# A change to a kernel

A Trainium2 kernel in raw Bass. Each change is traced through the code before it is run; then its result is given, and at the end why.

## The inputs

From the reference program:

~~~python
D_MODEL = 1024
BATCH = 1
SEQ = 256
DEPTH = 1
DEC_BATCH = 8
DEC_SEQ = 4
PAST_LEN = 2048
PAGE_SIZE = 128
RW_HEADS = 8
RW_HEAD_DIM = 64
RW_WIDTH = RW_HEADS * RW_HEAD_DIM
DECAY_LORA = 64
ICLR_LORA = 64
GATE_LORA = 128
RW_PROJ = 3 * RW_WIDTH + DECAY_LORA + ICLR_LORA + GATE_LORA
GN_EPS = 64e-5
CONV_WIDTH = D_MODEL - RW_WIDTH
CONV_GROUPS = 8
CONV_K = 31
LN_EPS = 1e-5
MIX_WIDTH = RW_WIDTH + CONV_WIDTH
IN_PROJ = RW_PROJ + 2 * CONV_WIDTH
N_MEM = 256
X_HEADS = 4
X_HEAD_DIM = D_MODEL // X_HEADS
ATTN_SCALE = X_HEAD_DIM ** -0.5
N_EXPERTS = 32
TOP_K = 4
D_EXPERT = D_MODEL
SWIGLU_LIMIT = 7.0
SWIGLU_ALPHA = 1.702
NORM_EPS = 1e-5
kernel_name = "hybrid_rwkv7_conformer_memxattn_moe_step"
~~~

The reference program's inputs, by name, type and shape:

~~~text
x_prompt: float32 [1, 256, 1024]
x_sample: float32 [8, 4, 1024]
mem_prompt: float32 [1, 256, 1024]
state_shift: float32 [1, 8, 1792]
state_wkv: float32 [1, 8, 8, 64, 64]
state_conv: float32 [1, 8, 30, 512]
cache_mem_k: float32 [1, 8, 256, 4, 256]
cache_mem_v: float32 [1, 8, 256, 4, 256]
g_mix: float32 [1, 1024]
w_in: float32 [1, 1024, 2816]
mu_shift: float32 [1, 1792]
w0: float32 [1, 512]
w_decay_up: float32 [1, 64, 512]
a0: float32 [1, 512]
w_iclr_up: float32 [1, 64, 512]
w_glora_up: float32 [1, 128, 512]
k_k: float32 [1, 512]
k_a: float32 [1, 512]
r_k: float32 [1, 8, 64]
gn_g: float32 [1, 512]
gn_b: float32 [1, 512]
dw_w: float32 [1, 31, 512]
dw_b: float32 [1, 512]
cln_g: float32 [1, 512]
cln_b: float32 [1, 512]
w_out: float32 [1, 1024, 1024]
g_xattn: float32 [1, 1024]
g_mem: float32 [1, 1024]
w_q: float32 [1, 1024, 1024]
w_mk: float32 [1, 1024, 1024]
w_mv: float32 [1, 1024, 1024]
w_o: float32 [1, 1024, 1024]
g_moe: float32 [1, 1024]
w_router: float32 [1, 1024, 32]
b_router: float32 [1, 32]
w_moe_gate: float32 [1, 32, 1024, 1024]
b_moe_gate: float32 [1, 32, 1024]
w_moe_up: float32 [1, 32, 1024, 1024]
b_moe_up: float32 [1, 32, 1024]
w_moe_down: float32 [1, 32, 1024, 1024]
b_moe_down: float32 [1, 32, 1024]
g_final: float32 [1024]
~~~

## The kernel

This version passes the check below. Parts that the changes do not touch are left out, as marked.

~~~python
from contextlib import ExitStack
import concourse.bass as bass
from concourse import mybir
F32 = mybir.dt.float32
I32 = mybir.dt.int32
ALU = mybir.AluOpType
ACT = mybir.ActivationFunctionType
AX = mybir.AxisListType
P = 128
D = 1024
KT = D // P
SEQ = 256
NB, NT = 8, 4
TOK = SEQ + NB * NT
TT = 3
NE, TOPK = 32, 4
CAP = 64
ROUNDS = -(-TOK // CAP)
PAIRS = NE // 2
SLOTS = 6
RW = 14
CT = 4
TAPS = 31
PEXT = 1 + SEQ + NB * (1 + NT)
EXT = TAPS - 1 + SEQ + NB * (TAPS - 1 + NT)
CH = 64
NC = 5
TW = NC * CH
MEM = 256
XH = 4
KAPPA = 0.6065306597126334
LEVELS = (2, 4, 8, 16, 32)
W_IN_ORDER = (12, 13, 4, 5, 6, 7, 0, 1, 2, 3, 8, 9, 10, 11, 14, 18, 15, 19, 16, 20, 17, 21)
VEC = dict(g_mix=0, g_mem=8, g_x=16, g_moe=24, mu=32, w0=46, a0=50, k_k=54, k_a=58, r_k=62, gn_g=66, gn_b=70,
           dw_b=74, cln_g=78, cln_b=82, dw_w=86)
VECW = 86 + CT * TAPS
CONST = dict(ident=(0, 128), ones=(128, 128), before=(256, 128), mean64=(384, 128), iota=(512, 64), istack=(576, 64),
             causal=(640, 128), causal_s=(768, 128), levels=(896, 6 * 64), of_sample=(1280, 8), not_sample=(1288, 8),
             valid=(1296, 3))
CONSTW = 1300
FRONT = ([("w_in", n, n % 2) for n in range(6)] + [("w_mk", n, n) for n in range(2)] + [("w_mv", n, n) for n in range(2)]
# ... lines 42 to 44 left out
FIRST_SLOT = 2
FRONT_FILLS = [sum(f[2] == i for f in FRONT) for i in range(SLOTS)]
def front_fill(name, part):
    at = [f[:2] for f in FRONT].index((name, part))
    slot = FRONT[at][2]
    return slot, sum(f[2] == slot for f in FRONT[:at])
def build(nc, A, O):
    with ExitStack() as ctx:
        def sb(name, shape, dt=F32):
            return ctx.enter_context(nc.sbuf_tensor(name, shape, dt))
        def sem(name):
            return ctx.enter_context(nc.semaphore(name))
        def part(base, at, *dims):
            n = 1
            for d in dims:
                n *= d
            a = base[:, at:at + n]
            names = "abcd"[:len(dims)]
            if len(dims) == 1:
                return a
            return a.rearrange(f"p ({' '.join(names)}) -> p {' '.join(names)}", **dict(zip(names, dims)))
        SLOT = 4 * D
        ring = sb("ring", [P, SLOTS * SLOT])
        scratch = ring[:, 2 * SLOT:]
        arena = sb("arena", [P, 23224])
        xT = sb("xT", [P, KT, TT * P])
# ... lines 71 to 73 left out
        def C(name):
            at, n = CONST[name]
            return const[:, at:at + n]
        def V(name, c=0):
            return vec[:, VEC[name] + c:VEC[name] + c + 1]
        ident, ones, mean64, istack = C("ident"), C("ones"), C("mean64"), C("istack")
        mexp = sb("mexp", [P, 1])
        rs = sb("rs", [P, TOK])
        PC = sb("PC", [P, CT, NC - 1])
        PCs = sb("PCs", [P, CT, NB])
# ... lines 84 to 86 left out
        hT = part(arena, 0, KT, TOK)
        memT = part(arena, 2304, KT, MEM)
        QB = part(arena, 0, NC, CT, 3 * CH)
        memK = part(arena, 4352, KT, MEM)
        memV = part(arena, 6400, 2, D)
        mix = part(arena, 8448, KT, TOK)
# ... lines 93 to 96 left out
        tmp = part(arena, 15544, CT, TW)
        tmp2 = part(arena, 16824, CT, TW)
        QK = part(arena, 12984, NC, CT, 3 * CH)
        Vtok = part(arena, 16824, NC, CT, CH)
        gate = part(arena, 18104, CT, TW)
        QR = part(arena, 19384, CT, NC, 3 * CH)
# ... lines 103 to 109 left out
        osam = part(arena, 17080, MEM)
        ssam = part(arena, 10752, NB, MEM)
        ssamT = part(arena, 2304, 2 * NB, P)
        x_tok = part(arena, 0, TT, D)
        h_tok = part(arena, 3072, TT, D)
        g_row = arena[:, 6144:7168]
        gf_row = arena[:, 7168:8192]
# ... lines 117 to 142 left out
        need = arena[:, 19844:19847]
        esum = arena[:, 19847:19850]
        ntop = arena[:, 19850:19853]
        ssq = arena[:, 19853:19856]
        rstd = ssq
# ... lines 148 to 150 left out
        before, iota, valid = C("before"), C("iota"), C("valid")
# ... lines 152 to 162 left out
        QS = part(scratch, 0, CT, CH)
        LT = part(scratch, 2560, NC, CT, P)
        X = part(scratch, 5120, NC, CT, P)
        XT = part(scratch, 7680, NC, CT, P)
# ... lines 167 to 173 left out
        WY = part(scratch, 16128, CT, CH)
# ... lines 175 to 178 left out
        t2 = part(scratch, 11520, CT, TW)
        ps = ctx.enter_context(nc.psum_tensor("ps", [P, 8, 512], F32))
        psX = ps[:, 0:2, :].rearrange("p b f -> p (b f)")
        psY = ps[:, 2:4, :].rearrange("p b f -> p (b f)")
        psG, psU, psD, psT = (ps[:, b, :] for b in (4, 5, 6, 7))
        psP = [psX, psY]
        NAMES = """sum_ps x_in const_in mem_in lora_in shift_ld ext_ld state_ld sq_done ms_done rstd h_done mem_h
            pool_i p_ps p_out z_done convgate u_done tl lora_ps sw_done a_done g_done kk_done scan cumex exps pc_done
            mk_ps mk_out mv_ps mv_out prep mix_b v_ps v_out cm_ps cm_out tok_ps tok_out lt_copied x0t x0_ps x0_out
            m_ready z_ps z_out xz_ps x_add xt_ps xt_out ws_ps ws_out u_ps u_out ys_ps s_out y_out st_ps s0_out
# ... lines 189 to 191 left out
            small_in xt_done xt_out2 ssq_done xg_done logit_ps max_done exp_done mask_done pos_ps
            comb_done combT_ps combT_out ydown_ps route_ready h_ready
            pick_ready disp_done xe_ready one_ready gate_done g_ready sig_ready up_done wpickT_done gT_ready hid_ready hT_done hT_ready
            ye_ready scat_done y_added fin_ssq out_ready out_sent round_pos pool_c dve_m""".split()
        S = {n: sem(n) for n in NAMES}
        slot_in = [sem(f"slot_in{i}") for i in range(SLOTS)]
        slot_free = [sem(f"slot_free{i}") for i in range(SLOTS)]
        block = ctx.enter_context(nc.Block())
        def counted(eng):
            n = {}
            def tell(name, ins, wait=True):
                ins.then_inc(S[name], 1)
                n[name] = n.get(name, 0) + 1
                if wait:
                    eng.wait_ge(S[name], n[name])
            return tell
        class Chain:
            def __init__(self, eng, s, base=0):
                self.eng, self.s, self.base, self.n = eng, s, base, 0
            def __call__(self, ins):
                ins.then_inc(self.s, 1)
                self.n += 1
                self.eng.wait_ge(self.s, self.base + self.n)
        @block.sync
        def _(sp):
# ... lines 217 to 221 left out
            def fill(name, n, *waits):
                i, _ = front_fill(name, n)
                for s, v in waits:
                    sp.wait_ge(S[s], v)
                src = A[name][n]
                dst = part(ring, i * SLOT, src.shape[1])
                sp.dma_start(dst, src).then_inc(slot_in[i], 16)
# ... lines 229 to 265 left out
            MATRICES = ((A["w_gate"], 0), (A["w_up"], 0), (A["w_gate"], 1), (A["w_down"], 0), (A["w_up"], 1), (A["w_down"], 1))
            last_front = [("wo_ps", 4), ("wo_ps", 8)] + [("sv_ps", n + 1) for n in range(4)]
            def experts(q, s, first):
                for n, (w, p) in enumerate(MATRICES):
                    for c in range(2):
                        i = (FIRST_SLOT + 2 * n + c) % SLOTS
                        if first and n < 3:
                            sem_, val = last_front[i]
                            sp.wait_ge(S[sem_], val)
                        else:
                            sp.wait_ge(slot_free[i], 2 * s + n // 3)
                        src = w[bass.ds(2 * q + p, 1), c * 512:(c + 1) * 512, :]
                        sp.dma_start(part(ring, i * SLOT, 4, D), src.rearrange("a (k p) f -> p (a k) f", p=P)).then_inc(slot_in[i], 16)
# ... lines 279 to 294 left out
        def rounds(eng, n, step_fn, before_round=None):
            with eng.Fori(0, ROUNDS) as r:
                with eng.If(n > r * CAP):
                    if before_round:
                        before_round(r)
                    with eng.Fori(0, PAIRS) as q:
                        step_fn(r, q, r * PAIRS + q)
        @block.gpsimd
        def _(pool):
            g = nc.gpsimd
            tell = counted(pool)
            tell("pool_i", g.memset(mexp[:, :], -0.5))
            tell("pool_i", g.memset(pext[:, :, 0:1], 0.0), False)
            tell("pool_i", g.memset(z[:, :, TOK:TW], 0.0), False)
            tell("pool_i", g.memset(ext[:, :, 0:TAPS - 1], 0.0), False)
            tell("pool_i", g.memset(rmask, 1.0))
            tell("pool_i", g.memset(rmask[:, :, 0:SEQ].rearrange("p c (n t) -> p c n t", t=CH)[:, :, :, 0:1], 0.0), False)
            tell("pool_i", g.memset(rmask[:, :, SEQ:TW].rearrange("p c (n t) -> p c n t", t=NT)[:, :, :, 0:1], 0.0), False)
            pool.wait_ge(S["shift_ld"], 16)
            tell("pool_i", g.tensor_copy(pext[:, :, 1 + SEQ:].rearrange("p c (b t) -> p c b t", b=NB)[:, :, :, 0:1],
                                         shift_in.unsqueeze(3)))
            def rsqrt(buf, need, done):
                pool.wait_ge(*need)
                tell(done, g.tensor_tensor(buf, buf, mexp[:, 0:1].broadcast_to(list(buf.shape)), ALU.pow))
            rsqrt(rs[:, :], (S["ms_done"], 1), "rstd")
            rsqrt(rs[:, 0:MEM], (S["ms_done"], 2), "rstd")
            pool.wait_ge(S["p_out"], 2 * RW)
            tell("pool_i", g.tensor_copy(shift_out[:, :, 0:1], pext[:, :, SEQ:SEQ + 1]), False)
            tell("pool_i", g.tensor_copy(shift_out[:, :, 1:].unsqueeze(3),
                                         pext[:, :, 1 + SEQ:].rearrange("p c (b t) -> p c b t", b=NB)[:, :, :, NT:NT + 1]))
            pool.dma_start(O["shift"], shift_out[:, :, :]).then_inc(S["conv_sent"], 16)
            rsqrt(tmp, (S["ms_done"], 3), "rstd")
            pool.wait_ge(S["exps"], 1)
            tell("pc_done", g.tensor_copy(PC[:, :, :].unsqueeze(3),
                                          Pm.rearrange("p c (n t) -> p c n t", t=CH)[:, :, 0:NC - 1, CH - 1:CH]), False)
            tell("pc_done", g.tensor_copy(PCs[:, :, :].unsqueeze(3),
                                          Pm[:, :, SEQ:TOK].rearrange("p c (n t) -> p c n t", t=NT)[:, :, :, NT - 1:NT]))
            pool.wait_ge(S["u_done"], 2 * CT)
            for c in range(CT):
                pool.dma_start(O["conv"][:, c, 0, :], ext[:, c, SEQ:SEQ + TAPS - 1]).then_inc(S["conv_sent"], 16)
# ... lines 335 to 350 left out
            pool.wait_ge(S["mk_out"], 8)
            pool.dma_start(O["mem_k"], memK).then_inc(S["osent"], 16)
            pool.wait_ge(S["mv_out"], 4)
            pool.dma_start(O["mem_v"], memV).then_inc(S["osent"], 16)
            pool.wait_ge(S["s0_out"], NC - 1)
            pool.dma_start(O["state_p"], S0T).then_inc(S["state_sent"], 16)
            pool.wait_ge(S["snew"], 2)
            pool.dma_start(O["state_s"], S0s).then_inc(S["osent"], 16)
            rsqrt(t2[:, :, 0:TOK], (S["ms_done"], 4), "rstd")
            rsqrt(rs[:, :], (S["ms_done"], 5), "rstd")
            rsqrt(rs[:, :], (S["ms_done"], 6), "rstd")
            pool.wait_ge(S["xres2"], KT)
            g.memset(zero, 1.0)
            g.memset(pos[:, :, NE:NE + 2], -1.0)
            tell("pool_c", g.memset(comb[:, :, NE:NE + 2], 0.0), False)
            for n in range(2):
                rsqrt(ssq, (S["ms_done"], n + 7), "rstd")
        @block.tensor
        def _(pe):
            readers = {}
            def take(*banks):
                for b in banks:
                    for s, v in readers.pop(b, []):
                        pe.wait_ge(S[s], v)
            def mm(out, lhsT, rhs, start=True, stop=True):
                return nc.tensor.matmul(out, lhsT, rhs, start=start, stop=stop)
            def linear(name, n, src, width, banks, done, first, reader, tiles=4):
                i, f = front_fill(name, n)
                pe.wait_ge(slot_in[i], 16 * (f + 1))
                for m in range(tiles):
                    b = banks[(first + m) % len(banks)]
                    take(b)
                    w = part(ring, i * SLOT, KT, 128 * tiles)
                    for k in range(KT):
                        last = mm(ps[:, b, 0:width], w[:, k, m * P:(m + 1) * P], src[:, k, 0:width], k == 0, k == KT - 1)
                    last.then_inc(S[done], 1)
                    readers[b] = [reader(first + m)]
            pe.wait_ge(S["const_in"], 32)
            for n, (src, w) in enumerate(((mix, TOK), (part(arena, 4352, KT, MEM), MEM))):
                pe.wait_ge(S["sq_done"], n + 1)
                for k in range(KT):
                    last = mm(ps[:, n, 0:w], ones, src[:, k, :], k == 0, k == KT - 1)
                last.then_inc(S["sum_ps"], 1)
                readers[n] = [("ms_done", n + 1)]
            pe.wait_ge(S["h_done"], KT)
            def p_reader(i):
                c = W_IN_ORDER[i]
                if c < RW:
                    return "p_out", 2 * (i + 1)
                return "u_done", 2 * ((i - RW) // 2 + 1)
# ... lines 401 to 410 left out
            for c in range(CT):
# ... lines 412 to 414 left out
                readers[4 + c] = [("a_done", c + 1)]
            pe.wait_ge(S["sq_done"], 3)
            for c in range(CT):
                take(4 + c)
                last = mm(ps[:, 4 + c, 0:TW], mean64, tmp[:, c, :])
                readers[4 + c] = [("ms_done", 3)]
            last.then_inc(S["sum_ps"], 1)
            pe.wait_ge(S["mem_h"], KT)
            for n in range(2):
                linear("w_mk", n, memT, MEM, range(4), "mk_ps", 4 * n, lambda m: ("mk_out", m + 1))
# ... lines 425 to 440 left out
            H = [slice(0, CH), slice(CH, P)]
# ... lines 442 to 515 left out
            INV = NC + (len(LEVELS) - 1) * (NC - 1)
# ... lines 517 to 520 left out
            def heads(f):
                for c in range(CT):
                    for h, o in enumerate(H):
                        last = f(c, h, o)
                return last
            for n in range(NC - 1):
                pe.wait_ge(S["s0_out"], n) if n else pe.wait_ge(S["lt_copied"], 3)
                def w_part(c, h, o):
                    mm(ps[o, 0, c * CH:(c + 1) * CH], QR[o, c, n, 0:CH], S0T[o, c, :], True, False)
                    return mm(ps[o, 0, c * CH:(c + 1) * CH], QK[o, n, c, 0:CH], Vtok[o, n, c, :], False, True)
# ... lines 531 to 536 left out
                def y_part(c, h, o):
                    out = ps[o, 2, c * P:(c + 1) * P]
                    mm(out, S0T[o, c, :], QR[o, c, n, CH:3 * CH], True, False)
                    mm(out, Vtok[o, n, c, :], QK[o, n, c, CH:3 * CH], False, False)
                    return mm(out, Usb[o, c, :], QB[o, n, c, CH:3 * CH], False, True)
# ... lines 542 to 546 left out
            R = [slice(0, NB * NT), slice(CH, CH + NB * NT)]
# ... lines 548 to 559 left out
            def ys_part(c, h, o):
                out = ps[o, 2, c * 32:(c + 1) * 32]
                r = R[h]
                mm(out, Vtok[r, n, c, :], QK[r, n, c, CH:CH + 32], True, False)
                return mm(out, Usb[r, c, :], QB[r, n, c, CH:CH + 32], False, True)
# ... lines 565 to 597 left out
            for n in range(2):
                linear("w_out", n, mix, TOK, range(8), "wout_ps", 4 * n, lambda m: ("xres", m + 1))
            pe.wait_ge(S["sq_done"], 6)
            take(0)
            for k in range(KT):
                last = mm(ps[:, 0, 0:TOK], ones, mix[:, k, :], k == 0, k == KT - 1)
            last.then_inc(S["sum_ps"], 1)
            readers[0] = [("ms_done", 6)]
            pe.wait_ge(S["h_done"], 2 * KT)
            for n in range(2):
                linear("w_q", n, hT, TOK, range(8), "q_ps", 4 * n, lambda m: ("q_out", m + 1))
# ... lines 609 to 716 left out
                def in_xe(p):
                    return lambda k: xe[:, k, p, :]
                def in_hT(k):
                    return hexT[:, k % 4, k // 4, :]
                def turn_hid(st):
                    pe.wait_ge(S["hid_ready"], st + 1)
                    for j in range(4):
                        last = nc.tensor.transpose(psT[:, j * P:(j + 1) * P], hid[:, j * P:(j + 1) * P], ident)
                    last.then_inc(S["hT_done"], 1)
                    pe.wait_ge(S["hT_ready"], st + 1)
                def scatter(p):
                    pe.wait_ge(S["ye_ready"], 2 * s + p + 1)
                    for j in range(TT):
                        t = 3 * p + j
                        if t >= 2:
                            pe.wait_ge(S["y_added"], 6 * s + 3 + t - 1)
                        for h in range(2):
                            last = nc.tensor.matmul(psP[t % 2][:, h * 512:(h + 1) * 512],
                                                    gT[CAP * h:CAP * h + CAP, p, j * P:(j + 1) * P],
                                                    ye[CAP * h:CAP * h + CAP, :], start=True, stop=True)
                        last.then_inc(S["scat_done"], 1)
# ... lines 738 to 766 left out
        def _(act):
            a = nc.scalar
            tell = counted(act)
            def copy(out, in_, scale=1.0):
                return a.activation(out, in_, ACT.Copy, scale=scale)
            act.wait_ge(S["x_in"], 16)
            tell("sq_done", a.activation(mix, xT[:, :, 0:TOK], ACT.Square))
            act.wait_ge(S["mem_in"], 16)
            tell("sq_done", a.activation(part(arena, 4352, KT, MEM), memT, ACT.Square))
            act.wait_ge(S["pool_i"], 8)
            for i, c in enumerate(W_IN_ORDER[:RW]):
                act.wait_ge(S["p_ps"], i + 1)
                tell("p_out", copy(pext[:, c, 1:1 + SEQ], ps[:, i % 8, 0:SEQ]), False)
# ... lines 780 to 785 left out
            for j in range(CT):
                act.wait_ge(S["p_ps"], RW + 2 * j + 2)
                if j >= 2:
                    act.wait_ge(S["u_done"], 2 * (j - 1))
                tell("convgate", a.activation(tmp2[:, j % 2, 0:TOK], ps[:, (RW + 2 * j + 1) % 8, 0:TOK], ACT.Sigmoid), False)
            for c in range(CT):
                act.wait_ge(S["lora_ps"], c + 1)
                if c == 0:
                    act.wait_ge(S["const_in"], 32)
                tell("sw_done", a.activation(sw[:, c, :], ps[:, c, 0:TW], ACT.Sigmoid, bias=V("w0", c)), False)
            for c in range(CT):
# ... lines 797 to 800 left out
                tell("g_done", copy(gate[:, c, :], ps[:, c, 0:TW]), False)
            act.wait_ge(S["kk_done"], 1)
            tell("sq_done", a.activation(tmp, kk, ACT.Square), False)
            act.wait_ge(S["scan"], 1)
            tell("exps", a.activation(Pm, cum, ACT.Exp, scale=-KAPPA), False)
            tell("exps", a.activation(Pinv, cum, ACT.Exp, scale=KAPPA), False)
            act.wait_ge(S["cumex"], 1)
# ... lines 808 to 843 left out
                tell("ws_out", copy(Wsb.rearrange("p c i -> p (c i)"), ps[:, 0, 0:256]), False)
            act.wait_ge(S["yc"], 1)
            tell("sq_done", a.activation(t1[:, :, 0:TOK], yT[:, :, 0:TOK], ACT.Square), False)
            act.wait_ge(S["cc"], 1)
            act.wait_ge(S["sum_ps"], 6)
            tell("sq_done", a.activation(t1[:, :, 0:TOK], mix[:, CT:, :], ACT.Square), False)
            act.wait_ge(S["cnorm"], CT)
            act.wait_ge(S["sum_ps"], 8)
            tell("csig", a.activation(t1[:, :, 0:TOK], mix[:, CT:, :], ACT.Sigmoid), False)
            act.wait_ge(S["xres"], KT)
            tell("sq_done", a.activation(mix, xT[:, :, 0:TOK], ACT.Square), False)
            for m in range(KT):
                act.wait_ge(S["q_ps"], m + 1)
                tell("q_out", copy(q[:, m, :], ps[:, m, 0:TOK]), False)
            act.wait_ge(S["s_max"], 1)
# ... lines 859 to 880 left out
            for j in range(TT):
                nc.scalar.activation(h_tok[:, j, :], x_tok[:, j, :], ACT.Square,
                                     accum_out=ssq[:, j:j + 1]).then_inc(S["ssq_done"], 1)
            act.wait_ge(S["max_done"], 1)
            for j in range(TT):
                nc.scalar.activation(comb[:, j, 0:NE], logit[:, j, :], ACT.Exp, bias=ntop[:, j:j + 1]).then_inc(S["exp_done"], 1)
            act.wait_ge(S["combT_ps"], 1)
            nc.scalar.activation(combT[:, :], psU[0:NE, 0:TT * P], ACT.Copy).then_inc(S["combT_out"], 1)
            act.wait_ge(S["route_ready"], 1)
            n = act.value_load(load_i[0:1, 0:1], min_val=0, max_val=TOK)
            def step(r, q, s):
# ... lines 892 to 895 left out
                for p in range(2):
# ... lines 897 to 901 left out
                    act.wait_ge(slot_free[(FIRST_SLOT + 1 + 4 * p) % SLOTS], 2 * s + 2)
                    nc.scalar.activation(ye, psD, ACT.Copy).then_inc(S["ye_ready"], 1)
            rounds(act, n, step)
            act.wait_ge(S["fin_ssq"], 1)
            for j in range(TT):
                nc.scalar.activation(h_tok[:, j, :], y[:, j, :], ACT.Square,
                                     accum_out=ssq[:, j:j + 1]).then_inc(S["ssq_done"], 1)
        @block.vector
        def _(dve):
            v = nc.vector
            tell = counted(dve)
            def tt(out, x, y, op):
                return v.tensor_tensor(out, x, y, op)
            def stt(out, x, s, y, o0, o1):
                return v.scalar_tensor_tensor(out, x, s, y, o0, o1)
            def link(ins):
                tell("dve_c", ins)
            MUL, ADD, SUB = ALU.mult, ALU.add, ALU.subtract
            dve.wait_ge(S["const_in"], 32)
            dve.wait_ge(S["x_in"], 16)
            def norm(n, sums, src, out, w, g, bank, done):
                dve.wait_ge(S["sum_ps"], sums)
                tell("ms_done", v.tensor_scalar(rs[:, 0:w], ps[:, bank, 0:w], 1.0 / D, 1e-5, MUL, ADD))
                dve.wait_ge(S["rstd"], n)
                for k in range(KT):
                    tell(done, stt(out[:, k, 0:w], src[:, k, 0:w], V(g, k), rs[:, 0:w], MUL, MUL), False)
            norm(1, 1, xT, hT, TOK, "g_mix", 0, "h_done")
            dve.wait_ge(S["h_done"], KT)
            norm(2, 2, memT, memT, MEM, "g_mem", 1, "mem_h")
            def shift(lo, hi):
                pe3 = pext[:, lo:hi, 1 + SEQ:].rearrange("p c (b t) -> p c b t", b=NB)
                tell("dve_c", tt(z[:, lo:hi, 0:SEQ], pext[:, lo:hi, 0:SEQ], pext[:, lo:hi, 1:1 + SEQ], SUB), False)
                link(tt(z[:, lo:hi, SEQ:TOK].rearrange("p c (b t) -> p c b t", b=NB), pe3[:, :, :, 0:NT], pe3[:, :, :, 1:], SUB))
                for c in range(lo, hi):
                    stt(z[:, c, 0:SEQ], z[:, c, 0:SEQ], V("mu", c), pext[:, c, 1:1 + SEQ], MUL, ADD)
                    zs = z[:, c, SEQ:TOK].rearrange("p (b t) -> p b t", b=NB)
                    last = stt(zs, zs, V("mu", c), pe3[:, c - lo, :, 1:], MUL, ADD)
                tell("z_done", last)
# ... lines 940 to 959 left out
            flat = "p c t -> p (c t)"
            tell("scan", v.tensor_tensor_scan(cum.rearrange(flat), rmask.rearrange(flat), sw.rearrange(flat), 0.0, MUL, ADD))
            tell("cumex", tt(sw, cum, sw, SUB))
            dve.wait_ge(S["sum_ps"], 3)
            tell("ms_done", v.tensor_scalar(tmp, ps[:, 4:8, 0:TW], 64.0, 1e-24, MUL, ALU.max))
            dve.wait_ge(S["a_done"], CT)
            for c in range(CT):
                last = v.tensor_scalar(kmod[:, c, :], iclr[:, c, :], 1.0, V("k_a", c), SUB, MUL)
            link(last)
            link(stt(kmod, kmod, 1.0, z[:, 4:8, :], ADD, MUL))
            dve.wait_ge(S["rstd"], 3)
            link(tt(kk, kk, tmp, MUL))
            dve.wait_ge(S["exps"], 3)
            QRv = QR.rearrange("p c n t -> p (c n) t")
            cn = "p c (n t) -> p (c n) t"
            dve.wait_ge(S["lora_ps"], 3 * CT)
            dve.wait_ge(S["pool_i"], 10)
            tt(iclr, kk, iclr, MUL)
            stt(QRv[:, :, 0:CH], kk.rearrange(cn, t=CH), -1.0, Pex.rearrange(cn, t=CH), MUL, MUL)
            tt(QRv[:, :, CH:P], z[:, 0:4, :].rearrange(cn, t=CH), Pm.rearrange(cn, t=CH), MUL)
# ... lines 980 to 986 left out
            def conv(lo, hi):
                for k in range(lo, hi):
                    for c in range(CT):
                        w = V("dw_w", c * TAPS + k)
                        xp = ext[:, c, k:k + SEQ]
                        xs = ext[:, c, TAPS - 1 + SEQ:].rearrange("p (b t) -> p b t", b=NB)[:, :, k:k + NT]
                        yp = mix[:, CT + c, 0:SEQ]
                        ys = mix[:, CT + c, SEQ:TOK].rearrange("p (b t) -> p b t", b=NB)
                        if k == 0:
                            v.tensor_scalar(yp, xp, w, V("dw_b", c), MUL, ADD)
                            last = v.tensor_scalar(ys, xs, w, V("dw_b", c), MUL, ADD)
                        else:
                            dve.wait_ge(S["conv"], CT * (k - 1) + c + 1)
                            stt(yp, xp, w, yp, MUL, ADD)
                            last = stt(ys, xs, w, ys, MUL, ADD)
                        last.then_inc(S["conv"], 1)
            dve.wait_ge(S["pool_i"], 8)
            conv(0, 10)
            for n in range(NC):
                keep = C("causal" if n < NC - 1 else "causal_s").unsqueeze(1).broadcast_to([P, CT, P])
# ... lines 1007 to 1009 left out
            def level(l):
                return C("levels")[:, l * 64:(l + 1) * 64].unsqueeze(1).broadcast_to([P, 2 * CT, 64])
# ... lines 1012 to 1071 left out
            y0 = yT[:, :, 0:TOK]
            dve.wait_ge(S["sum_ps"], 5)
            tell("yc", tt(y0, y0, ps[:, 0:4, 0:TOK], SUB))
            dve.wait_ge(S["sum_ps"], 6)
            tell("ms_done", v.tensor_scalar(t2[:, :, 0:TOK], ps[:, 4:8, 0:TOK], 64e-5, None, ADD))
            rsb = rs[:, :].unsqueeze(1).broadcast_to([P, CT, TOK])
            cv = mix[:, CT:, :]
            dve.wait_ge(S["sum_ps"], 7)
            link(v.tensor_scalar(rs[:, :], ps[:, 0, 0:TOK], 1.0 / (CT * P), None, MUL))
            tell("cc", tt(cv, cv, rsb, SUB))
            dve.wait_ge(S["rstd"], 4)
            link(tt(y0, y0, t2[:, :, 0:TOK], MUL))
            for c in range(CT):
                last = v.tensor_scalar(y0[:, c, :], y0[:, c, :], V("gn_g", c), V("gn_b", c), MUL, ADD)
            link(last)
            link(tt(y0, y0, mix[:, 0:CT, :], ADD))
            link(tt(mix[:, 0:CT, :], y0, gate[:, :, 0:TOK], MUL))
            dve.wait_ge(S["sum_ps"], 8)
            tell("ms_done", v.tensor_scalar(rs[:, :], ps[:, 1, 0:TOK], 1.0 / (CT * P), 1e-5, MUL, ADD))
            dve.wait_ge(S["rstd"], 5)
            link(tt(cv, cv, rsb, MUL))
            for c in range(CT):
                tell("cnorm", v.tensor_scalar(cv[:, c, :], cv[:, c, :], V("cln_g", c), V("cln_b", c), MUL, ADD), c == CT - 1)
            dve.wait_ge(S["csig"], 1)
            tell("mix_done", tt(cv, cv, t1[:, :, 0:TOK], MUL))
            for m in range(KT):
                dve.wait_ge(S["wout_ps"], m + 1)
                tell("xres", tt(xT[:, m, 0:TOK], xT[:, m, 0:TOK], ps[:, m, 0:TOK], ADD))
            norm(6, 9, xT, hT, TOK, "g_x", 0, "h_done")
            dve.wait_ge(S["s_ps"], 1)
            link(v.tensor_reduce(amax[:, 0:8], ps[:, 0:4, :].rearrange("p h (t m) -> p (h t) m", t=2), AX.X, ALU.max))
            tell("s_max", v.tensor_scalar(amax[:, 0:8], amax[:, 0:8], -1.0 / 16, None, MUL))
# ... lines 1104 to 1122 left out
            for k in range(KT):
                last = nc.vector.tensor_scalar(xT[:, k, :], xT[:, k, :], V("g_moe", k), None, ALU.mult)
            last.then_inc(S["xg_done"], 1)
            dve.wait_ge(S["ssq_done"], 3)
            nc.vector.tensor_scalar(ssq, ssq, 1.0 / D, 1e-5, ALU.mult, ALU.add).then_inc(S["ms_done"], 1)
            dve.wait_ge(S["rstd"], 7)
            dve.wait_ge(S["logit_ps"], 1)
            for j in range(TT):
                nc.vector.scalar_tensor_tensor(logit[:, j, :], psT[:, j * NE:(j + 1) * NE], rstd[:, j:j + 1], b_r,
                                               ALU.mult, ALU.add).then_inc(S["dve_m"], 1)
            link.n += 3
            dve.wait_ge(S["dve_m"], link.n)
            for j in range(TT):
                nc.vector.max(top8[:, j, :], logit[:, j, :]).then_inc(S["dve_m"], 1)
# ... lines 1137 to 1140 left out
            nc.vector.tensor_tensor(over[:, :, :], logit[:, :, :], v4, ALU.is_gt).then_inc(S["dve_m"], 1)
            nc.vector.tensor_tensor(tie[:, :, :], logit[:, :, :], v4, ALU.is_equal).then_inc(S["dve_m"], 1)
            link.n += 2
            dve.wait_ge(S["dve_m"], link.n)
            nc.vector.tensor_reduce(need, over[:, :, :], AX.X, ALU.add).then_inc(S["dve_m"], 1)
            dve.wait_ge(S["pool_c"], 1)
            for j in range(TT):
                nc.vector.tensor_tensor_scan(tiecum[:, j, :], zero, tie[:, j, :], 0.0, ALU.mult, ALU.add).then_inc(S["dve_m"], 1)
# ... lines 1149 to 1166 left out
            nc.vector.tensor_scalar(pos[:, :, 0:NE], pos[:, :, 0:NE], CAP - 1.0, None, ALU.add).then_inc(S["dve_m"], 1)
            nc.vector.tensor_reduce(load, psG[:, TT * NE:(TT + 1) * NE], AX.X, ALU.max).then_inc(S["dve_m"], 1)
# ... lines 1169 to 1177 left out
                nc.vector.tensor_tensor(y[:, j, :], x_tok[:, j, :], psP[j % 2][:, :], ALU.add).then_inc(S["y_added"], 1)
# ... lines 1179 to 1181 left out
            PICKS, LINKS = 2, 4
            per_round = (PAIRS + 1) * PICKS + PAIRS * LINKS
            def make_pick(q, link):
                for p in range(2):
                    nc.vector.tensor_tensor(pick[:, :, p, :], iota[:, 0:CAP].unsqueeze(1).broadcast_to([P, TT, CAP]),
                                            pos[:, :, bass.ds(2 * q + p, 1)].broadcast_to([P, TT, CAP]), ALU.is_equal).then_inc(S["dve_m"], 1)
                link.n += 2
                dve.wait_ge(S["dve_m"], link.base + link.n)
                for p in range(2):
                    for h in range(2):
                        last = nc.vector.tensor_tensor(wpick[:, :, p, h, :], pick[:, :, p, :],
                                                       comb[:, :, bass.ds(2 * q + p, 1)].broadcast_to([P, TT, CAP]), ALU.mult)
                last.then_inc(S["pick_ready"], 1)
            def next_round(r):
                nc.vector.tensor_scalar(pos[:, :, 0:NE], pos[:, :, 0:NE], -float(CAP), None, ALU.add).then_inc(S["round_pos"], 1)
                dve.wait_ge(S["round_pos"], r + 1)
                make_pick(0, Chain(dve, S["dve_m"], base + r * per_round))
            def step(r, q, s):
# ... lines 1200 to 1203 left out
                def gate(p):
                    dve.wait_ge(S["gate_done"], 2 * s + p + 1)
                    nc.vector.tensor_scalar(gmin, psG, 7.0, None, ALU.min).then_inc(S["g_ready"], 1)
                def swiglu(p):
                    dve.wait_ge(S["g_ready"], 2 * s + p + 1)
                    dve.wait_ge(S["up_done"], 2 * s + p + 1)
                    link(nc.vector.tensor_scalar(ug, psU, 7.0, -7.0, ALU.min, ALU.max))
                    link(nc.vector.scalar_tensor_tensor(ug, ug, 1.0, gmin, ALU.add, ALU.mult))
                    dve.wait_ge(S["sig_ready"], 2 * s + p + 1)
                    nc.vector.tensor_tensor(hid, ug, sig, ALU.mult).then_inc(S["hid_ready"], 1)
# ... lines 1214 to 1219 left out
                for t in range(2 * TT):
                    dve.wait_ge(S["scat_done"], 6 * s + t + 1)
                    nc.vector.tensor_tensor(y[:, t % TT, :], y[:, t % TT, :], psP[t % 2][:, :], ALU.add).then_inc(S["y_added"], 1)
            rounds(dve, n, step, next_round)
            nc.vector.tensor_copy(load, load_i[:, :]).then_inc(S["fin_ssq"], 1)
            dve.wait_ge(S["ssq_done"], 6)
            nc.vector.tensor_scalar(ssq, ssq, 1.0 / D, 1e-5, ALU.mult, ALU.add).then_inc(S["ms_done"], 1)
            dve.wait_ge(S["rstd"], 8)
            for j in range(TT):
                nc.vector.scalar_tensor_tensor(h_tok[:, j, :], y[:, j, :], rstd[:, j:j + 1], gf_row, ALU.mult, ALU.mult).then_inc(S["out_ready"], 1)
def constants():
    import numpy as np
    c = np.zeros((P, CONSTW), np.float32)
    def put(name, a):
        at, n = CONST[name]
        c[:, at:at + n] = a
    p = np.arange(P)[:, None]
    t = np.arange(P)[None, :]
    put("ident", p == t)
    put("ones", 1)
    put("before", p < t)
    put("mean64", (p // CH == t // CH) / CH)
    put("iota", np.arange(CAP)[None, :])
    put("istack", p % CH == np.arange(CH)[None, :])
    s = p % CH
    u = t % CH
    causal = np.where(t < CH, s < u, s <= u)
    put("causal", causal)
    put("causal_s", causal & (s // NT == u // NT) & (s < NB * NT) & (u < NB * NT))
    u = np.arange(CH)[None, :]
    put("levels", np.concatenate([(s // (2 * b) == u // (2 * b)) & (s // b < u // b) for b in (1,) + LEVELS], axis=1))
    put("of_sample", p % (NB * NT) // NT == np.arange(NB)[None, :])
    put("not_sample", np.where(p % (NB * NT) // NT == np.arange(NB)[None, :], 0, -1e30))
    put("valid", np.arange(TT)[None, :] * P + p < TOK)
    return c
def kernel(**inputs):
# ... lines 1256 to 1260 left out
    def cols(v):
        return v.reshape(-1, P).T
    def halves(w):
        return np.stack([w[:, n * 512:(n + 1) * 512].reshape(KT, P, 512).transpose(1, 0, 2).reshape(P, -1) for n in range(2)])
    xT = np.zeros((P, KT, TT * P), f)
# ... lines 1266 to 1292 left out
    for k, v in arr.items():
        v = np.ascontiguousarray(v)
        feed["in_" + k] = v
        A[k] = nc.dram_tensor("in_" + k, v.shape, F32, kind="ExternalInput").ap()
    A["w_in"] = [A[f"w_in{n}"] for n in range(6)]
    O = {k: nc.dram_tensor("out_" + k, s, F32, kind="ExternalOutput").ap() for k, s in dict(
# ... lines 1299 to 1312 left out
~~~

## The check

Each version is built for the chip and then run in the instruction-level simulator with its race detector on. The run must end, and the outputs must be finite and agree with the reference within bounds. A version can fail by a data race, a semaphore race, a deadlock, NaN or inf, wrong values, a read of memory that it has not written, or a refusal by the build. The simulator fills memory that was never written with NaN and refuses most reads of bytes that still belong to an earlier tile.

## Change 1, to the kernel above

~~~diff
--- before.py
+++ after.py
@@ -77,7 +77,7 @@
         def V(name, c=0):
             return vec[:, VEC[name] + c:VEC[name] + c + 1]
         ident, ones, mean64, istack = C("ident"), C("ones"), C("mean64"), C("istack")
-        mexp = sb("mexp", [P, 1])
+        eps = sb("eps", [P, 2])
         rs = sb("rs", [P, TOK])
         PC = sb("PC", [P, CT, NC - 1])
         PCs = sb("PCs", [P, CT, NB])
@@ -110,6 +110,7 @@
         osam = part(arena, 17080, MEM)
         ssam = part(arena, 10752, NB, MEM)
         ssamT = part(arena, 2304, 2 * NB, P)
+        rs_mem = tmp2[:, 0, 0:MEM]
         x_tok = part(arena, 0, TT, D)
         h_tok = part(arena, 3072, TT, D)
         g_row = arena[:, 6144:7168]
@@ -182,7 +183,7 @@
         psY = ps[:, 2:4, :].rearrange("p b f -> p (b f)")
         psG, psU, psD, psT = (ps[:, b, :] for b in (4, 5, 6, 7))
         psP = [psX, psY]
-        NAMES = """sum_ps x_in const_in mem_in lora_in shift_ld ext_ld state_ld sq_done ms_done rstd h_done mem_h
+        NAMES = """sum_ps x_in const_in mem_in lora_in shift_ld ext_ld state_ld sq_done root h_done mem_h
             pool_i p_ps p_out z_done convgate u_done tl lora_ps sw_done a_done g_done kk_done scan cumex exps pc_done
             mk_ps mk_out mv_ps mv_out prep mix_b v_ps v_out cm_ps cm_out tok_ps tok_out lt_copied x0t x0_ps x0_out
             m_ready z_ps z_out xz_ps x_add xt_ps xt_out ws_ps ws_out u_ps u_out ys_ps s_out y_out st_ps s0_out
@@ -192,7 +193,7 @@
             small_in xt_done xt_out2 ssq_done xg_done logit_ps max_done exp_done mask_done pos_ps
             comb_done combT_ps combT_out ydown_ps route_ready h_ready
             pick_ready disp_done xe_ready one_ready gate_done g_ready sig_ready up_done wpickT_done gT_ready hid_ready hT_done hT_ready
-            ye_ready scat_done y_added fin_ssq out_ready out_sent round_pos pool_c dve_m""".split()
+            ye_ready scat_done y_added fin_ssq out_ready out_sent round_pos fin_recip pool_c dve_m""".split()
         S = {n: sem(n) for n in NAMES}
         slot_in = [sem(f"slot_in{i}") for i in range(SLOTS)]
         slot_free = [sem(f"slot_free{i}") for i in range(SLOTS)]
@@ -303,7 +304,8 @@
         def _(pool):
             g = nc.gpsimd
             tell = counted(pool)
-            tell("pool_i", g.memset(mexp[:, :], -0.5))
+            tell("pool_i", g.memset(eps[:, 0:1], 1e-5), False)
+            tell("pool_i", g.memset(eps[:, 1:2], 64e-5), False)
             tell("pool_i", g.memset(pext[:, :, 0:1], 0.0), False)
             tell("pool_i", g.memset(z[:, :, TOK:TW], 0.0), False)
             tell("pool_i", g.memset(ext[:, :, 0:TAPS - 1], 0.0), False)
@@ -313,17 +315,11 @@
             pool.wait_ge(S["shift_ld"], 16)
             tell("pool_i", g.tensor_copy(pext[:, :, 1 + SEQ:].rearrange("p c (b t) -> p c b t", b=NB)[:, :, :, 0:1],
                                          shift_in.unsqueeze(3)))
-            def rsqrt(buf, need, done):
-                pool.wait_ge(*need)
-                tell(done, g.tensor_tensor(buf, buf, mexp[:, 0:1].broadcast_to(list(buf.shape)), ALU.pow))
-            rsqrt(rs[:, :], (S["ms_done"], 1), "rstd")
-            rsqrt(rs[:, 0:MEM], (S["ms_done"], 2), "rstd")
             pool.wait_ge(S["p_out"], 2 * RW)
             tell("pool_i", g.tensor_copy(shift_out[:, :, 0:1], pext[:, :, SEQ:SEQ + 1]), False)
             tell("pool_i", g.tensor_copy(shift_out[:, :, 1:].unsqueeze(3),
                                          pext[:, :, 1 + SEQ:].rearrange("p c (b t) -> p c b t", b=NB)[:, :, :, NT:NT + 1]))
             pool.dma_start(O["shift"], shift_out[:, :, :]).then_inc(S["conv_sent"], 16)
-            rsqrt(tmp, (S["ms_done"], 3), "rstd")
             pool.wait_ge(S["exps"], 1)
             tell("pc_done", g.tensor_copy(PC[:, :, :].unsqueeze(3),
                                           Pm.rearrange("p c (n t) -> p c n t", t=CH)[:, :, 0:NC - 1, CH - 1:CH]), False)
@@ -356,15 +352,10 @@
             pool.dma_start(O["state_p"], S0T).then_inc(S["state_sent"], 16)
             pool.wait_ge(S["snew"], 2)
             pool.dma_start(O["state_s"], S0s).then_inc(S["osent"], 16)
-            rsqrt(t2[:, :, 0:TOK], (S["ms_done"], 4), "rstd")
-            rsqrt(rs[:, :], (S["ms_done"], 5), "rstd")
-            rsqrt(rs[:, :], (S["ms_done"], 6), "rstd")
             pool.wait_ge(S["xres2"], KT)
             g.memset(zero, 1.0)
             g.memset(pos[:, :, NE:NE + 2], -1.0)
             tell("pool_c", g.memset(comb[:, :, NE:NE + 2], 0.0), False)
-            for n in range(2):
-                rsqrt(ssq, (S["ms_done"], n + 7), "rstd")
         @block.tensor
         def _(pe):
             readers = {}
@@ -391,7 +382,7 @@
                 for k in range(KT):
                     last = mm(ps[:, n, 0:w], ones, src[:, k, :], k == 0, k == KT - 1)
                 last.then_inc(S["sum_ps"], 1)
-                readers[n] = [("ms_done", n + 1)]
+                readers[n] = [("root", n + 1)]
             pe.wait_ge(S["h_done"], KT)
             def p_reader(i):
                 c = W_IN_ORDER[i]
@@ -417,7 +408,7 @@
             for c in range(CT):
                 take(4 + c)
                 last = mm(ps[:, 4 + c, 0:TW], mean64, tmp[:, c, :])
-                readers[4 + c] = [("ms_done", 3)]
+                readers[4 + c] = [("root", 3)]
             last.then_inc(S["sum_ps"], 1)
             pe.wait_ge(S["mem_h"], KT)
             for n in range(2):
@@ -602,7 +593,7 @@
             for k in range(KT):
                 last = mm(ps[:, 0, 0:TOK], ones, mix[:, k, :], k == 0, k == KT - 1)
             last.then_inc(S["sum_ps"], 1)
-            readers[0] = [("ms_done", 6)]
+            readers[0] = [("root", 6)]
             pe.wait_ge(S["h_done"], 2 * KT)
             for n in range(2):
                 linear("w_q", n, hT, TOK, range(8), "q_ps", 4 * n, lambda m: ("q_out", m + 1))
@@ -770,10 +761,16 @@
             def copy(out, in_, scale=1.0):
                 return a.activation(out, in_, ACT.Copy, scale=scale)
             act.wait_ge(S["x_in"], 16)
-            tell("sq_done", a.activation(mix, xT[:, :, 0:TOK], ACT.Square))
+            tell("sq_done", a.activation(mix, xT[:, :, 0:TOK], ACT.Square), False)
             act.wait_ge(S["mem_in"], 16)
-            tell("sq_done", a.activation(part(arena, 4352, KT, MEM), memT, ACT.Square))
-            act.wait_ge(S["pool_i"], 8)
+            tell("sq_done", a.activation(part(arena, 4352, KT, MEM), memT, ACT.Square), False)
+            def root(sums, out, in_, scale, eps_at=None):
+                act.wait_ge(S["sum_ps"], sums)
+                bias = 0.0 if eps_at is None else eps[:, eps_at:eps_at + 1]
+                tell("root", a.activation(out, in_, ACT.Sqrt, scale=scale, bias=bias), False)
+            act.wait_ge(S["pool_i"], 9)
+            root(1, rs[:, :], ps[:, 0, 0:TOK], 1.0 / D, 0)
+            root(2, rs_mem, ps[:, 1, 0:MEM], 1.0 / D, 0)
             for i, c in enumerate(W_IN_ORDER[:RW]):
                 act.wait_ge(S["p_ps"], i + 1)
                 tell("p_out", copy(pext[:, c, 1:1 + SEQ], ps[:, i % 8, 0:SEQ]), False)
@@ -787,6 +784,8 @@
                 act.wait_ge(S["p_ps"], RW + 2 * j + 2)
                 if j >= 2:
                     act.wait_ge(S["u_done"], 2 * (j - 1))
+                else:
+                    act.wait_ge(S["mem_h"], KT)
                 tell("convgate", a.activation(tmp2[:, j % 2, 0:TOK], ps[:, (RW + 2 * j + 1) % 8, 0:TOK], ACT.Sigmoid), False)
             for c in range(CT):
                 act.wait_ge(S["lora_ps"], c + 1)
@@ -801,6 +800,7 @@
                 tell("g_done", copy(gate[:, c, :], ps[:, c, 0:TW]), False)
             act.wait_ge(S["kk_done"], 1)
             tell("sq_done", a.activation(tmp, kk, ACT.Square), False)
+            root(3, tmp, ps[:, 4:8, 0:TW], 64.0)
             act.wait_ge(S["scan"], 1)
             tell("exps", a.activation(Pm, cum, ACT.Exp, scale=-KAPPA), False)
             tell("exps", a.activation(Pinv, cum, ACT.Exp, scale=KAPPA), False)
@@ -844,14 +844,15 @@
                 tell("ws_out", copy(Wsb.rearrange("p c i -> p (c i)"), ps[:, 0, 0:256]), False)
             act.wait_ge(S["yc"], 1)
             tell("sq_done", a.activation(t1[:, :, 0:TOK], yT[:, :, 0:TOK], ACT.Square), False)
+            root(6, t2[:, :, 0:TOK], ps[:, 4:8, 0:TOK], 1.0, 1)
             act.wait_ge(S["cc"], 1)
-            act.wait_ge(S["sum_ps"], 6)
             tell("sq_done", a.activation(t1[:, :, 0:TOK], mix[:, CT:, :], ACT.Square), False)
+            root(8, rs[:, :], ps[:, 1, 0:TOK], 1.0 / (CT * P), 0)
             act.wait_ge(S["cnorm"], CT)
-            act.wait_ge(S["sum_ps"], 8)
             tell("csig", a.activation(t1[:, :, 0:TOK], mix[:, CT:, :], ACT.Sigmoid), False)
             act.wait_ge(S["xres"], KT)
             tell("sq_done", a.activation(mix, xT[:, :, 0:TOK], ACT.Square), False)
+            root(9, rs[:, :], ps[:, 0, 0:TOK], 1.0 / D, 0)
             for m in range(KT):
                 act.wait_ge(S["q_ps"], m + 1)
                 tell("q_out", copy(q[:, m, :], ps[:, m, 0:TOK]), False)
@@ -881,6 +882,8 @@
             for j in range(TT):
                 nc.scalar.activation(h_tok[:, j, :], x_tok[:, j, :], ACT.Square,
                                      accum_out=ssq[:, j:j + 1]).then_inc(S["ssq_done"], 1)
+            act.wait_ge(S["ssq_done"], 3)
+            tell("root", a.activation(ssq, ssq, ACT.Sqrt, scale=1.0 / D, bias=eps[:, 0:1]), False)
             act.wait_ge(S["max_done"], 1)
             for j in range(TT):
                 nc.scalar.activation(comb[:, j, 0:NE], logit[:, j, :], ACT.Exp, bias=ntop[:, j:j + 1]).then_inc(S["exp_done"], 1)
@@ -906,6 +909,8 @@
             for j in range(TT):
                 nc.scalar.activation(h_tok[:, j, :], y[:, j, :], ACT.Square,
                                      accum_out=ssq[:, j:j + 1]).then_inc(S["ssq_done"], 1)
+            act.wait_ge(S["ssq_done"], 6)
+            tell("root", a.activation(ssq, ssq, ACT.Sqrt, scale=1.0 / D, bias=eps[:, 0:1]), False)
         @block.vector
         def _(dve):
             v = nc.vector
@@ -919,15 +924,14 @@
             MUL, ADD, SUB = ALU.mult, ALU.add, ALU.subtract
             dve.wait_ge(S["const_in"], 32)
             dve.wait_ge(S["x_in"], 16)
-            def norm(n, sums, src, out, w, g, bank, done):
-                dve.wait_ge(S["sum_ps"], sums)
-                tell("ms_done", v.tensor_scalar(rs[:, 0:w], ps[:, bank, 0:w], 1.0 / D, 1e-5, MUL, ADD))
-                dve.wait_ge(S["rstd"], n)
+            def norm(n, src, out, rs, w, g, done):
+                dve.wait_ge(S["root"], n)
+                link(v.reciprocal(rs, rs))
                 for k in range(KT):
-                    tell(done, stt(out[:, k, 0:w], src[:, k, 0:w], V(g, k), rs[:, 0:w], MUL, MUL), False)
-            norm(1, 1, xT, hT, TOK, "g_mix", 0, "h_done")
+                    tell(done, stt(out[:, k, 0:w], src[:, k, 0:w], V(g, k), rs, MUL, MUL), False)
+            norm(1, xT, hT, rs[:, :], TOK, "g_mix", "h_done")
             dve.wait_ge(S["h_done"], KT)
-            norm(2, 2, memT, memT, MEM, "g_mem", 1, "mem_h")
+            norm(2, memT, memT, rs_mem, MEM, "g_mem", "mem_h")
             def shift(lo, hi):
                 pe3 = pext[:, lo:hi, 1 + SEQ:].rearrange("p c (b t) -> p c b t", b=NB)
                 tell("dve_c", tt(z[:, lo:hi, 0:SEQ], pext[:, lo:hi, 0:SEQ], pext[:, lo:hi, 1:1 + SEQ], SUB), False)
@@ -960,20 +964,20 @@
             flat = "p c t -> p (c t)"
             tell("scan", v.tensor_tensor_scan(cum.rearrange(flat), rmask.rearrange(flat), sw.rearrange(flat), 0.0, MUL, ADD))
             tell("cumex", tt(sw, cum, sw, SUB))
-            dve.wait_ge(S["sum_ps"], 3)
-            tell("ms_done", v.tensor_scalar(tmp, ps[:, 4:8, 0:TW], 64.0, 1e-24, MUL, ALU.max))
             dve.wait_ge(S["a_done"], CT)
             for c in range(CT):
                 last = v.tensor_scalar(kmod[:, c, :], iclr[:, c, :], 1.0, V("k_a", c), SUB, MUL)
             link(last)
             link(stt(kmod, kmod, 1.0, z[:, 4:8, :], ADD, MUL))
-            dve.wait_ge(S["rstd"], 3)
+            dve.wait_ge(S["root"], 3)
+            link(v.tensor_scalar(tmp, tmp, 1e-12, None, ALU.max))
+            link(v.reciprocal(tmp, tmp))
             link(tt(kk, kk, tmp, MUL))
             dve.wait_ge(S["exps"], 3)
             QRv = QR.rearrange("p c n t -> p (c n) t")
             cn = "p c (n t) -> p (c n) t"
             dve.wait_ge(S["lora_ps"], 3 * CT)
-            dve.wait_ge(S["pool_i"], 10)
+            dve.wait_ge(S["pool_i"], 11)
             tt(iclr, kk, iclr, MUL)
             stt(QRv[:, :, 0:CH], kk.rearrange(cn, t=CH), -1.0, Pex.rearrange(cn, t=CH), MUL, MUL)
             tt(QRv[:, :, CH:P], z[:, 0:4, :].rearrange(cn, t=CH), Pm.rearrange(cn, t=CH), MUL)
@@ -1000,7 +1004,7 @@
                             stt(yp, xp, w, yp, MUL, ADD)
                             last = stt(ys, xs, w, ys, MUL, ADD)
                         last.then_inc(S["conv"], 1)
-            dve.wait_ge(S["pool_i"], 8)
+            dve.wait_ge(S["pool_i"], 9)
             conv(0, 10)
             for n in range(NC):
                 keep = C("causal" if n < NC - 1 else "causal_s").unsqueeze(1).broadcast_to([P, CT, P])
@@ -1072,23 +1076,21 @@
             y0 = yT[:, :, 0:TOK]
             dve.wait_ge(S["sum_ps"], 5)
             tell("yc", tt(y0, y0, ps[:, 0:4, 0:TOK], SUB))
-            dve.wait_ge(S["sum_ps"], 6)
-            tell("ms_done", v.tensor_scalar(t2[:, :, 0:TOK], ps[:, 4:8, 0:TOK], 64e-5, None, ADD))
             rsb = rs[:, :].unsqueeze(1).broadcast_to([P, CT, TOK])
             cv = mix[:, CT:, :]
             dve.wait_ge(S["sum_ps"], 7)
             link(v.tensor_scalar(rs[:, :], ps[:, 0, 0:TOK], 1.0 / (CT * P), None, MUL))
             tell("cc", tt(cv, cv, rsb, SUB))
-            dve.wait_ge(S["rstd"], 4)
+            dve.wait_ge(S["root"], 4)
+            link(v.reciprocal(t2[:, :, 0:TOK], t2[:, :, 0:TOK]))
             link(tt(y0, y0, t2[:, :, 0:TOK], MUL))
             for c in range(CT):
                 last = v.tensor_scalar(y0[:, c, :], y0[:, c, :], V("gn_g", c), V("gn_b", c), MUL, ADD)
             link(last)
             link(tt(y0, y0, mix[:, 0:CT, :], ADD))
             link(tt(mix[:, 0:CT, :], y0, gate[:, :, 0:TOK], MUL))
-            dve.wait_ge(S["sum_ps"], 8)
-            tell("ms_done", v.tensor_scalar(rs[:, :], ps[:, 1, 0:TOK], 1.0 / (CT * P), 1e-5, MUL, ADD))
-            dve.wait_ge(S["rstd"], 5)
+            dve.wait_ge(S["root"], 5)
+            link(v.reciprocal(rs[:, :], rs[:, :]))
             link(tt(cv, cv, rsb, MUL))
             for c in range(CT):
                 tell("cnorm", v.tensor_scalar(cv[:, c, :], cv[:, c, :], V("cln_g", c), V("cln_b", c), MUL, ADD), c == CT - 1)
@@ -1097,7 +1099,7 @@
             for m in range(KT):
                 dve.wait_ge(S["wout_ps"], m + 1)
                 tell("xres", tt(xT[:, m, 0:TOK], xT[:, m, 0:TOK], ps[:, m, 0:TOK], ADD))
-            norm(6, 9, xT, hT, TOK, "g_x", 0, "h_done")
+            norm(6, xT, hT, rs[:, :], TOK, "g_x", "h_done")
             dve.wait_ge(S["s_ps"], 1)
             link(v.tensor_reduce(amax[:, 0:8], ps[:, 0:4, :].rearrange("p h (t m) -> p (h t) m", t=2), AX.X, ALU.max))
             tell("s_max", v.tensor_scalar(amax[:, 0:8], amax[:, 0:8], -1.0 / 16, None, MUL))
@@ -1123,9 +1125,8 @@
             for k in range(KT):
                 last = nc.vector.tensor_scalar(xT[:, k, :], xT[:, k, :], V("g_moe", k), None, ALU.mult)
             last.then_inc(S["xg_done"], 1)
-            dve.wait_ge(S["ssq_done"], 3)
-            nc.vector.tensor_scalar(ssq, ssq, 1.0 / D, 1e-5, ALU.mult, ALU.add).then_inc(S["ms_done"], 1)
-            dve.wait_ge(S["rstd"], 7)
+            dve.wait_ge(S["root"], 7)
+            link(nc.vector.reciprocal(rstd, ssq))
             dve.wait_ge(S["logit_ps"], 1)
             for j in range(TT):
                 nc.vector.scalar_tensor_tensor(logit[:, j, :], psT[:, j * NE:(j + 1) * NE], rstd[:, j:j + 1], b_r,
@@ -1222,9 +1223,9 @@
                     nc.vector.tensor_tensor(y[:, t % TT, :], y[:, t % TT, :], psP[t % 2][:, :], ALU.add).then_inc(S["y_added"], 1)
             rounds(dve, n, step, next_round)
             nc.vector.tensor_copy(load, load_i[:, :]).then_inc(S["fin_ssq"], 1)
-            dve.wait_ge(S["ssq_done"], 6)
-            nc.vector.tensor_scalar(ssq, ssq, 1.0 / D, 1e-5, ALU.mult, ALU.add).then_inc(S["ms_done"], 1)
-            dve.wait_ge(S["rstd"], 8)
+            dve.wait_ge(S["root"], 8)
+            nc.vector.reciprocal(rstd, ssq).then_inc(S["fin_recip"], 1)
+            dve.wait_ge(S["fin_recip"], 1)
             for j in range(TT):
                 nc.vector.scalar_tensor_tensor(h_tok[:, j, :], y[:, j, :], rstd[:, j:j + 1], gf_row, ALU.mult, ALU.mult).then_inc(S["out_ready"], 1)
 def constants():
~~~

### Trace

1. Hunks in order.
   - `mexp [P,1]` becomes `eps [P,2]`, and `rs_mem = tmp2[:, 0, 0:MEM]` is added over arena words 16824..17079.
   - Semaphores: `ms_done` and `rstd` go; `root` and `fin_recip` arrive.
   - GpSimd: one more `pool_i` increment; every `rsqrt` is removed.
   - TensorE: three `readers` entries name `root`.
   - ScalarE: two squares lose their self-wait; `root()` is added for sums 1, 2, 3, 6, 8, 9 and twice on `ssq`; `convgate` gains a `mem_h` wait.
   - VectorE: `tensor_scalar` plus the pow round trip becomes a wait on `root` plus `reciprocal`; `pool_i` thresholds become 9 and 11.

2. Space and semaphore count. `eps` adds four bytes per partition. Some allocations are left out, so no total can be formed. Two semaphores leave and two come, so the count is unchanged.

3. `pool_i` recounted: eps 1, 2; pext 3; z 4; ext 5; rmask 6, 7, 8; the shift copy 9; `shift_out` 10, 11. The first `rmask` memset waits at 6, before the strided memsets over it. ScalarE waits 9 before the first `root`, so both `eps` columns are written before any bias read. VectorE's 9 and 11 match the old 8 and 10. Left-out lines with an absolute `pool_i` value cannot be judged.

4. `root` numbering. ScalarE issues sums 1, 2, 3, 6, 8, 9, which give root 1..6, then `ssq` gives 7 and 8. VectorE waits 1, 2 (norm), 3 (`tmp`), 4 (`t2`), 5 (`rs`), 6 (norm), 7 and 8. TensorE's readers name 1, 2, 3 and 6. All agree. Every increment comes from ScalarE, whose queue the Trainium skill describes as strict FIFO.

5. Dropped self-waits on `sq_done`. Does anything on ScalarE reread `mix` or words 4352 onward too early? TensorE reads them after `pe.wait_ge(S["sq_done"], n + 1)`, and `root(1)` and `root(2)` wait for `sum_ps` 1 and 2. The in-place `memT` writes of VectorE wait for root 2, which follows the square that read `memT`.

6. First norms. `root(1)` reads bank 0 into `rs`; `root(2)` reads bank 1 into `rs_mem`. TensorE's later use of those banks takes root 1 and 2. `link(v.reciprocal(rs, rs))` waits on `dve_c` before the eight products read the result, so the same-engine read-after-write hazard the skill warns of is covered. Widths agree: 288 for `rs`, 256 for `rs_mem` against `w=MEM`.

7. `rs_mem` against `tmp2`. Who else holds 16824..17079 then? `tmp` ends at 16824, `osam` begins at 17080, and `Vtok` is later. The passing `convgate` for j=0 already overwrites these words after only a `p_ps` wait, so data needed beyond that point is unlikely to lie there. Does `convgate` overwrite `rs_mem` while norm 2 reads it? For j=0 and 1 it waits `mem_h` 8, and the eighth product is the last reader. That wait cannot stall: norm 2 depends only on `root` 2 and `h_done` 8, both issued before it. For j=2, the j=0 wait already stands earlier in the queue.

8. Sum 3. ScalarE squares `kk` into `tmp` (`sq_done` 3), TensorE multiplies it into banks 4..7 and increments `sum_ps` to 3, then `root(3, tmp, ps[:, 4:8, 0:TW], 64.0)` overwrites `tmp`. TensorE's reads are over by then. Is there a cycle? Sum 3 needs `a_done`, issued earlier by ScalarE, and `sq_done` 3, issued just before the wait. None. VectorE waits root 3, clamps at 1e-12 and takes the reciprocal, each linked. With pad columns zero this gives 1e12 times 0, finite, the same as max(1e-24)^-0.5. Later TensorE users of banks 4..7 take root 3.

9. Sums 5 to 8. `yc` releases the square into `t1`, then `root(6)` waits `sum_ps` 6 and writes `t2` from banks 4..7. Meanwhile VectorE reads bank 0 for sum 7; the banks differ, so no collision. Could `root(6)` ahead of the `cc` wait deadlock? `cc` itself waits `sum_ps` 7, so sum 6 cannot depend on `cc`. The removed `sum_ps` 6 and 8 waits protected `t1`; `root(6)` and `root(8)` contain the same waits and precede the writes of `t1`.
   `t2` aliases scratch. VectorE work older than `yc`, and TensorE work older than sum 6, precede the write.

10. `rs` across engines. VectorE writes `rs` from sum 7, links, and `cc` reads it. ScalarE waits `cc`, squares, then `root(8)` writes `rs`: the earlier reader is done. VectorE waits root 5, inverts, multiplies, and goes on to `cnorm`, `mix_done` and `xres`. `root(9)` comes after `act.wait_ge(S["xres"], KT)`, so the product that read `rs` has completed. Norm 6 waits root 6, which implies `sum_ps` 9.

11. `ssq`. Three accumulating squares bring `ssq_done` to 3; ScalarE waits 3 before the in-place `Sqrt`, and VectorE waits root 7. `link(nc.vector.reciprocal(rstd, ssq))`: which `link`? `link.n += 3` follows with no definition between, so it is already the `Chain` on `dve_m`; the call adds one to both the semaphore and `n`, and relative waits stay matched. Is `base` in `next_round` derived from `link.n`? That line is left out (VectorE part), as are any absolute `dve_m` waits. The last reciprocal uses `fin_recip` with its own wait, after the loops, so it leaves the `per_round` arithmetic alone.

12. Removed GpSimd work. The `ms_done` waits leave together with the pow instructions. The next operations keep their own guards: `exps` 1 before `PC`, `xres2` 8 before `zero`, `pos` and `comb`. No printed line still uses `rsqrt`, `mexp`, `ms_done` or `rstd` as a semaphore; a left-out use would be a missing name at build.

13. Legality. ScalarE reads fp32 PSUM and SBUF and takes a `[P,1]` bias at fp32. `root(3)` passes bias 0.0, an immediate of the kind ACTIVATE accepts. The largest PSUM read is 4 × 320 = 1280 elements, under the 4K limit. The reciprocals are VectorE on SBUF. Sqrt followed by VectorE reciprocal is the route the skill advises instead of `Rsqrt`. Scales and epsilons equal the old ones: 1/1024 with 1e-5, 1.0 with 64e-5, 1/512 with 1e-5. Sqrt error measured at 58 ULP is small.

14. Weighing. No fault was found in printed lines. The residue is left-out text: `base`, and stray references to removed names. The riskiest new access is `rs_mem` inside `tmp2`; `act.wait_ge(S["mem_h"], KT)` closes it. The forecast is a pass.

Verdict before the run: it passes the check (chance of passing: 86 in 100).

### Result

The version passed the check.

## Why change 1 passed

A near version deadlocked:

~~~text
DeadlockException: Deadlock detected!
simulate(): machine quiescent with 27 timeline(s) still parked — deadlock:
  core 0 I-2493: parked on SemWait { wait: SyncWait { sync_type: semaphore, id: 114, ant_name: Some("p_ps"), wait_mode: sem_ge_imm, wait_value: Some(1), wait_reg: None }, receive_overhead_ns: 8 }
  core 0 I-2866: parked on SemWait { wait: SyncWait { sync_type: semaphore, id: 110, ant_name: Some("rstd"), wait_mode: sem_ge_imm, wait_value: Some(1), wait_reg: None }, receive_overhead_ns: 7 }
[cut]
~~~

From that version to this one (the hunks that bear on the fault; 20 others are left out):

~~~diff
--- before.py
+++ after.py
@@ -183,5 +184,5 @@
         psG, psU, psD, psT = (ps[:, b, :] for b in (4, 5, 6, 7))
         psP = [psX, psY]
-        NAMES = """sum_ps x_in const_in mem_in lora_in shift_ld ext_ld state_ld sq_done ms_done rstd h_done mem_h
+        NAMES = """sum_ps x_in const_in mem_in lora_in shift_ld ext_ld state_ld sq_done root h_done mem_h
             pool_i p_ps p_out z_done convgate u_done tl lora_ps sw_done a_done g_done kk_done scan cumex exps pc_done
             mk_ps mk_out mv_ps mv_out prep mix_b v_ps v_out cm_ps cm_out tok_ps tok_out lt_copied x0t x0_ps x0_out
@@ -761,8 +762,14 @@
                 return a.activation(out, in_, ACT.Copy, scale=scale)
             act.wait_ge(S["x_in"], 16)
-            tell("sq_done", a.activation(mix, xT[:, :, 0:TOK], ACT.Square))
+            tell("sq_done", a.activation(mix, xT[:, :, 0:TOK], ACT.Square), False)
             act.wait_ge(S["mem_in"], 16)
-            tell("sq_done", a.activation(part(arena, 4352, KT, MEM), memT, ACT.Square))
-            act.wait_ge(S["pool_i"], 8)
+            tell("sq_done", a.activation(part(arena, 4352, KT, MEM), memT, ACT.Square), False)
+            def root(sums, out, in_, scale, eps_at=None):
+                act.wait_ge(S["sum_ps"], sums)
+                bias = 0.0 if eps_at is None else eps[:, eps_at:eps_at + 1]
+                tell("root", a.activation(out, in_, ACT.Sqrt, scale=scale, bias=bias), False)
+            act.wait_ge(S["pool_i"], 9)
+            root(1, rs[:, :], ps[:, 0, 0:TOK], 1.0 / D, 0)
+            root(2, rs_mem, ps[:, 1, 0:MEM], 1.0 / D, 0)
             for i, c in enumerate(W_IN_ORDER[:RW]):
                 act.wait_ge(S["p_ps"], i + 1)
@@ -910,13 +925,12 @@
             dve.wait_ge(S["const_in"], 32)
             dve.wait_ge(S["x_in"], 16)
-            def norm(n, sums, src, out, w, g, bank, done):
-                dve.wait_ge(S["sum_ps"], sums)
-                tell("ms_done", v.tensor_scalar(rs[:, 0:w], ps[:, bank, 0:w], 1.0 / D, 1e-5, MUL, ADD))
-                dve.wait_ge(S["rstd"], n)
+            def norm(n, src, out, rs, w, g, done):
+                dve.wait_ge(S["root"], n)
+                link(v.reciprocal(rs, rs))
                 for k in range(KT):
-                    tell(done, stt(out[:, k, 0:w], src[:, k, 0:w], V(g, k), rs[:, 0:w], MUL, MUL), False)
-            norm(1, 1, xT, hT, TOK, "g_mix", 0, "h_done")
+                    tell(done, stt(out[:, k, 0:w], src[:, k, 0:w], V(g, k), rs, MUL, MUL), False)
+            norm(1, xT, hT, rs[:, :], TOK, "g_mix", "h_done")
             dve.wait_ge(S["h_done"], KT)
-            norm(2, 2, memT, memT, MEM, "g_mem", 1, "mem_h")
+            norm(2, memT, memT, rs_mem, MEM, "g_mem", "mem_h")
             def shift(lo, hi):
                 pe3 = pext[:, lo:hi, 1 + SEQ:].rearrange("p c (b t) -> p c b t", b=NB)
~~~

Every wait for a root needs an increment that some engine still issues. Change 1 removes GpSimd's `rsqrt` calls, the printed source of `rstd`.

The passing version moves the increment to ScalarE: `root(1, rs[:, :], ps[:, 0, 0:TOK], 1.0 / D, 0)` ends in `tell("root", ...)`. VectorE's `norm` waits `dve.wait_ge(S["root"], n)` with n = 1. The call stands before ScalarE's `p_ps` loop and needs only `sum_ps` 1, `pool_i` 9 and earlier work, so it cannot wait on what it feeds.

The near version shows what this prevents. Its side of the diff still has `dve.wait_ge(S["rstd"], n)` and no `root` on ScalarE, while the `rsqrt` removal is not among its printed hunks. The printed headers show that it was already made: the shift is one line both at 183 and at 761, whereas change 1, from the original kernel, loses ten lines over that stretch, all in its GpSimd hunks. In the message I-2866 is parked on `rstd` ≥ 1, which fits `norm(1, ...)` on VectorE. `h_done` then never reaches 8, TensorE stays at `pe.wait_ge(S["h_done"], KT)`, and no `p_ps` increment comes. I-2493, parked on `p_ps` ≥ 1, fits ScalarE's first loop trip. The message names semaphores, not engines; the other parked timelines are cut, so the TensorE link is read from the code.

The rule, that a semaphore wait without an increment never ends, comes from code and message; the debugging page lists unsatisfiable waits as a hang cause.

The trace in hindsight. Step 4 decided it, matching `root` 1 to 8 with every wait; step 12 checked that no printed wait kept the old names.

Step 7 is false in "depends only on `root` 2 and `h_done` 8, both issued before it". `h_done` is incremented by VectorE's norm 1, not from ScalarE's queue, and the `link` inside norm 2 adds a `dve_c` wait. The conclusion stands, since norm 1 needs `root` 1, issued earlier.

Step 13 is false in that Sqrt followed by a reciprocal is the advised route: the skill gives the other order, VectorE's reciprocal followed by a Sqrt ACTIVATE. The result is the same function, and the version passed with Sqrt first.

Step 7's "unlikely to lie there" was a guess. Step 8's ScalarE source of `a_done` and step 11's `base` rested on left-out lines. The pass settles those doubts, and the stray names or absolute `pool_i` values of steps 3 and 12, for the simulator; a chip was not run.

To carry over. When a change moves a producer from one engine to another, match every wait on the old semaphore with an increment that still exists. Check too that the new producer stands on its queue before any wait that depends on its result.
